# A change to a kernel

A Trainium2 kernel in raw Bass. Each change is traced through the code before it is run; then its result is given, and at the end why.

## The inputs

From the reference program:

~~~python
D_MODEL = 1024
BATCH = 1
SEQ = 512
DEPTH = 2
HEAD_DIM = 64
A_HEADS = 4
A_PATTERNS = ((128, 1), (512, 4), (2048, 16))
B_HEADS = 4
B_Q_RANK = 384
B_KV_RANK = 256
B_NOPE = 64
B_ROPE = 32
B_V = 64
C_Q_HEADS = 8
C_KV_HEADS = 2
GRID_W = 64
ROPE_THETA = 10000.0
REL_BUCKETS = 32
REL_MAX_DIST = 1024
D_FF = 4 * D_MODEL
Q_BLOCK = 128
EPS = 1e-6
NEG_BIG = -1e30
ALPHA = (2 * DEPTH) ** 0.25
BETA = (8 * DEPTH) ** -0.25
ADA_INIT = 0.1
A_W = A_HEADS * HEAD_DIM
IN_SIZES = (A_W, A_W, A_W,
            B_Q_RANK, B_KV_RANK, B_ROPE,
            C_Q_HEADS * HEAD_DIM, C_KV_HEADS * HEAD_DIM, C_KV_HEADS * HEAD_DIM)
IN_COLS = sum(IN_SIZES)
IN_SPLITS = tuple(int(v) for v in np.cumsum(IN_SIZES)[:-1])
MIX_OUT = A_W + B_HEADS * B_V + C_Q_HEADS * HEAD_DIM
kernel_name = 'hybrid_dilated_mla_axialgqa_encoder'
_drawn_inputs = setup_inputs
def setup_inputs(seed: int = 0) -> dict:
    key = jax.random.key(seed)
    ks = jax.random.split(key, 20)
    f32 = jnp.float32
    nrm = lambda k, shape, s: jax.random.normal(k, shape, f32) * s
    gain = lambda k, shape: 1.0 + 0.01 * jax.random.normal(k, shape, f32)
    return {
        'x': nrm(ks[0], (BATCH, SEQ, D_MODEL), 1.0),
        'c': nrm(ks[1], (BATCH, D_MODEL), 1.0),
        'w_ada': nrm(ks[2], (DEPTH, D_MODEL, 6 * D_MODEL), ADA_INIT * D_MODEL ** -0.5),
        'b_ada': nrm(ks[3], (DEPTH, 6 * D_MODEL), 0.01),
        'w_in': nrm(ks[4], (DEPTH, D_MODEL, IN_COLS), D_MODEL ** -0.5),
        'mla_q_norm': gain(ks[5], (DEPTH, B_Q_RANK)),
        'mla_w_uq': nrm(ks[6], (DEPTH, B_Q_RANK, B_HEADS * (B_NOPE + B_ROPE)), B_Q_RANK ** -0.5),
        'mla_kv_norm': gain(ks[7], (DEPTH, B_KV_RANK)),
        'mla_w_ukv': nrm(ks[8], (DEPTH, B_KV_RANK, B_HEADS * (B_NOPE + B_V)), B_KV_RANK ** -0.5),
        'gqa_q_norm': gain(ks[9], (DEPTH, HEAD_DIM)),
        'gqa_k_norm': gain(ks[10], (DEPTH, HEAD_DIM)),
        'rel_bias': nrm(ks[11], (REL_BUCKETS, A_HEADS), 0.5),
        'w_o': nrm(ks[12], (DEPTH, MIX_OUT, D_MODEL), BETA * MIX_OUT ** -0.5),
        'ln1_g': gain(ks[13], (DEPTH, D_MODEL)),
        'ln1_b': nrm(ks[14], (DEPTH, D_MODEL), 0.01),
        'w1': nrm(ks[15], (DEPTH, D_MODEL, D_FF), D_MODEL ** -0.5),
        'w2': nrm(ks[16], (DEPTH, D_FF, D_MODEL), BETA * D_FF ** -0.5),
        'ln2_g': gain(ks[17], (DEPTH, D_MODEL)),
        'ln2_b': nrm(ks[18], (DEPTH, D_MODEL), 0.01),
    }
def setup_inputs(seed=0):
    import zlib
    import numpy as np
    out = dict(_drawn_inputs(seed))
    spreads = {}
    factors = {'b_ada': 4.586,
     'mla_q_norm': 8.0,
     'mla_w_uq': 2.759,
     'mla_kv_norm': 8.0,
     'gqa_q_norm': 8.0,
     'gqa_k_norm': 8.0,
     'rel_bias': 3.589,
     'ln1_g': 3.778,
     'ln1_b': 3.781,
     'ln2_g': 3.9,
     'ln2_b': 3.82}
    for name, (base, spread) in spreads.items():
        noise = np.random.default_rng([zlib.crc32(name.encode()), seed]).standard_normal(out[name].shape)
        drawn = base * np.exp(spread * noise) if base else spread * noise
        out[name] = __import__('jax').numpy.asarray(drawn.astype(out[name].dtype))
    for name, factor in factors.items():
        out[name] = (out[name] * factor).astype(out[name].dtype)
    return out
~~~

## The kernel

This version passes the check below. Parts that the changes do not touch are left out, as marked.

~~~python
import concourse.bass as bass
from concourse import mybir
from contextlib import ExitStack
import numpy as np
D = 1024
S = 512
DEPTH = 2
P = 128
KT = D // P
TT = S // P
HD = 64
FF = 4 * D
# ... lines 13 to 35 left out
JOBS = [("lnp", 8, 0), ("lnq", 8, 0), ("cqa", 4, 0), ("cqkv", 4, 0), ("bcq", 4, 0), ("bckv", 4, 0),
        ("av", 4, 0), ("tc", 2, 2), ("tk", 1, 3), ("aqk", 4, 0), ("tkv", 1, 2), ("uq", 2, 2),
        ("uk", 2, 0), ("bv", 4, 0), ("adm", 2, 0), ("ad0", 2, 0),
        ("wo0", 0, 4), ("wo1", 0, 4), ("lnr", 8, 0), ("lns", 8, 0), ("w1", 4, 0)]
FIRST_LAYER_ONLY = ("ad0", "adm")
JOB = {name: i for i, (name, _, _) in enumerate(JOBS)}
CHAIN = [name for name, _, _ in JOBS if name not in FIRST_LAYER_ONLY]
EVICTS = {"bckv": "AAAA", "av": "AAAA", "tc": "AADD", "tk": "ADDD", "aqk": "AAAA", "tkv": "DDA", "uq": "AADD"}
READY = {"lnp": 8, "lnq": 8, "tc": 4, "tk": 4, "tkv": 3, "uq": 4, "uk": 2, "bv": 4, "lnr": 8, "lns": 8}
# ... lines 45 to 48 left out
B_LAYER = sum(READY.values())
HEADS = [("C", h) for h in range(8)] + [("A", h) for h in range(4)] + [("B", h) for h in range(4)]
NH = len(HEADS)
KV = [i // 4 if i < 8 else i - 6 for i in range(NH)]
NKV = KV[-1] + 1
UNITS = NH * TT
T_LAG, LO_LAG, PV_LAG = 3, 4, 6
# ... lines 56 to 64 left out
def a_at(l, name):
    return l * A_FIRST + sum(a for n, a, _ in JOBS[:JOB[name]] if l == 0 or n not in FIRST_LAYER_ONLY)
def relus_at(l, gm):
    mods = min(gm, 2) * WIDE + max(gm - 2, 0) if l == 0 else min(gm, 1) * WIDE
    return a_at(l, "w1") + 4 + 4 * gm + mods
def d_before(name):
    return sum(d for _, _, d in JOBS[:JOB[name]])
def ready_before(name):
    return sum(READY.get(n, 0) for n, _, _ in JOBS[:JOB[name]])
def trunk(nc, t_in, out, scratch):
    F32, F32R = mybir.dt.float32, mybir.dt.float32r
    ALU, ACT, AX = mybir.AluOpType, mybir.ActivationFunctionType, mybir.AxisListType
    with ExitStack() as ctx:
        usable = nc.sbuf_usable_end - nc.sbuf_base - 1024
        ctx.enter_context(nc.sbuf_tensor("arena", [P, usable // 4], F32))
# ... lines 80 to 133 left out
        vB = over("vB", [P, TT, 256], 38912)
# ... lines 135 to 146 left out
        krope = over("krope", [P, TT, ROPE], 92160)
        cst = over("cst", [P, TT, 640], 18432)
        rt1 = over("rt1", [P, 640], 28672)
        rt2 = over("rt2", [P, 640], 31232)
        rsq = over("rsq", [P, TT, 640], 45056)
        sq_cq = over("sq_cq", [P, TT, RQ], 55296)
        sq_ckv = over("sq_ckv", [P, TT, RKV], 61440)
        cqT_hi = over("cqT_hi", [P, 3, S], 45056, F32R)
        cqT_lo = over("cqT_lo", [P, 3, S], 51200, F32R)
        ckvT_hi = over("ckvT_hi", [P, 2, S], 57344, F32R)
        ckvT_lo = over("ckvT_lo", [P, 2, S], 61440, F32R)
        u_hi = over("u_hi", [P, 5, 512], 65536, F32R)
        u_raw = over("u_raw", [P, 5, 512], 75776)
        u_lo = over("u_lo", [P, 5, 512], 75776, F32R)
        cq = over("cq", [P, TT, RQ], 86016)
        lnrow = over("lnrow", [P, 2, D], 34816)
        lnx_g = nc.alloc_sbuf_tensor_at("lnx_g", [P, D], F32, offset=hT_at + 4 * 2 * S)
        lnx_b = nc.alloc_sbuf_tensor_at("lnx_b", [P, D], F32, offset=hT_at + 4 * KT * S + 4 * 2 * S)
        lnxrow = over("lnxrow", [P, 2, D], 0)
        h2_hi = over("h2_hi", [P, 2, 4, S], 0, F32R)
        h2_lo = over("h2_lo", [P, 2, 4, S], 16384, F32R)
        acc = over("acc", [P, TT, D], 43008)
        relu = over("relu", [P, 2, S], 59392)
        sqr = over("sqr", [P, 2, S], 63488)
        relb = over("relb", [32, 4, P], 0)
        rel = over("rel", [32, 4], 2048)
        onehot = over("onehot", [32, 1024], 4096)
        lncnt = over("lncnt", [P, 1024], 8192)
        frow = over("frow", [P, 4, 1024], 12288)
        bank = [ctx.enter_context(nc.psum_tensor(f"bank{i}", [P, 512], F32)) for i in range(8)]
# ... lines 177 to 187 stand in the diff
            return (ODD, EVEN, ODD) if u == 0 else (EVEN, ODD, EVEN)
        def ln_bank(job, k):
            return banks(JOB[job])[k // 2][:, 256 * (k % 2):256 * (k % 2) + 256]
        def pair_tmp(k):
            return tmp[:, (k % 4) // 2, 256 * (k % 2):256 * (k % 2) + 256]
        def pair_cols(p):
            return slice(256 * p, 256 * p + 256)
        def t_bank(u):
            return bank[(3, 4, 7)[u % 3]]
        def sem(name):
            return ctx.enter_context(nc.semaphore(name))
        c_in, rel_in, table_in, const_in, x_in, small_in, up_in, ln_in, lnx_in, ropec_in = map(
            sem, ("c_in", "rel_in", "table_in", "const_in", "x_in", "small_in", "up_in", "ln_in", "lnx_in",
                  "ropec_in"))
        slab_in = [sem(f"slab_in{i}") for i in range(RING)]
        ada_in = [sem(f"ada_in{i}") for i in range(2)]
        band_in = [sem(f"band_in{i}") for i in range(2)]
        band_out, stored = sem("band_out"), sem("stored")
        setup_pool, setup_dve, setup_act, setup_pe = map(sem, ("setup_pool", "setup_dve", "setup_act", "setup_pe"))
        slab_hi_done, slab_lo_done, slab_free = sem("slab_hi_done"), sem("slab_lo_done"), sem("slab_free")
        up_hi_done, up_lo_done = sem("up_hi_done"), sem("up_lo_done")
        ada_half, mod_ready = sem("ada_half"), sem("mod_ready")
        bank_ready, evac_act, evac_dve = sem("bank_ready"), sem("evac_act"), sem("evac_dve")
        aff_ready = sem("aff_ready")
        xhat_ready, xhat_high = sem("xhat_ready"), sem("xhat_high")
        x_ready = sem("x_ready")
        ht_ready = sem("ht_ready")
        csq_done, cms_done, crstd_done, c_roped = map(sem, ("csq_done", "cms_done", "crstd_done", "c_roped"))
        bms_done, brstd_done, kr_roped = sem("bms_done"), sem("brstd_done"), sem("kr_roped")
        wo_tile, ff_tile = sem("wo_tile"), sem("ff_tile")
# ... lines 218 to 236 left out
        def new_kv(i):
            return i == 0 or KV[i] != KV[i - 1]
# ... lines 239 to 255 left out
        def _(sp):
            sp.dma_start(c_col[:, 0, :], t_in["c_col"]).then_inc(c_in, 16)
            sp.dma_start(rel[:, :], t_in["rel_bias"]).then_inc(rel_in, 16)
            def ada_load(lay, col, half):
                src = t_in["w_ada"][lay, 512 * half:512 * half + 512, col].rearrange("(k p) n -> p k n", p=P)
                sp.dma_start(ada_w[:, half, :, :], src).then_inc(ada_in[half], 16)
                if half == 0:
                    sp.dma_start(ada_b[0:1, :], t_in["b_ada"][lay, :, col]).then_inc(ada_in[0], 16)
            sp.wait_ge(setup_pool, 1)
            for n in range(2 * AHEAD):
                if n >= 2:
                    sp.wait_ge(ada_half, n - 1)
                ada_load(0, slice(512 * (n // 2), 512 * (n // 2) + 512), n % 2)
                if n == 1:
                    sp.dma_start(onehot[:, :], t_in["onehot"]).then_inc(table_in, 16)
                    sp.dma_start(lncnt[:, :], t_in["lncnt"].broadcast_to([P, 1024])).then_inc(table_in, 16)
                if n == 3:
                    sp.dma_start(X[:, :, :], t_in["x"].rearrange("(t p) d -> p t d", p=P)).then_inc(x_in, 16)
                if n == 2 * AHEAD - 1:
                    sp.dma_start(ropeT[:, :, :], t_in["ropeT"]).then_inc(const_in, 16)
                    sp.dma_start(ropeK[:, :, :, :], t_in["ropeK"]).then_inc(const_in, 16)
            def slab(dst_slot, src, at):
                wait_apart(sp, slab_free, at)
                sp.dma_start(slab_raw[:, dst_slot, 0:src.shape[-1]], src).then_inc(slab_in[dst_slot], 16)
            for l in range(DEPTH):
                for i in range(PRE):
                    name, col, width = CHUNKS[i // 8]
                    k = i % 8
                    if name == "w_o":
                        k = WO_ORDER[k]
                    slab(i % RING, t_in[name][l, k * P:(k + 1) * P, col:col + width], l * SLABS + i + 1)
                    if i == 7:
                        wait_apart(sp, aff_ready, l * 2 + 1)
                        sp.dma_start(colpack[:, :], t_in["colpack"][l]).then_inc(small_in, 16)
# ... lines 290 to 298 stand in the diff
                            sp.wait_ge(ada_half, 2 * AHEAD + n - 1)
                            col = 512 * ADA_COLS[n // 2]
                            ada_load(0, slice(col, col + 512), n % 2)
                    if l == 0 and i != 55:
                        ada_loads()
                    if i == 55:
                        wait_apart(sp, slab_free, l * SLABS + RING + 8 * (A_QK + 1))
                        if l > 0:
                            sp.dma_start(lnx_g[:, :], t_in["ln_rows"][l, 0:1, :].broadcast_to([P, D])
                                         ).then_inc(lnx_in, 16)
                            sp.dma_start(lnx_b[:, :], t_in["ln_rows"][l, 1:2, :].broadcast_to([P, D])
                                         ).then_inc(lnx_in, 16)
                        sp.wait_ge(ada_half, 2 * (LAST_AT if l else AHEAD + 4))
                        for h in range(4):
                            if h >= 2:
                                wait_apart(sp, maxed, l * UNITS + 4 * (7 + h))
                            src = bass.AP(tensor=scratch.tensor, offset=scratch.offset + h * P * 1024 + 127,
                                          ap=[[1023, P], [1, 896]])
                            sp.dma_start(bands[h % 2][:, :], src).then_inc(band_in[h % 2], 16)
                        if l == 0:
                            sp.wait_ge(maxed, 48)
                            ada_loads()
                        if l > 0:
                            wait_apart(sp, head_ready, l * NH + 13)
                            for j in range(2):
                                sp.dma_start(lnxrow[:, j, :], t_in["ln_rows"][l, j:j + 1, :].broadcast_to([P, D])
                                             ).then_inc(lnx_in, 16)
                wait_apart(sp, y_ready, l * NH + NH)
                sp.dma_start(lnrow[:, 0, :], t_in["ln_rows"][l, 2:3, :].broadcast_to([P, D])).then_inc(ln_in, 16)
                sp.dma_start(lnrow[:, 1, :], t_in["ln_rows"][l, 3:4, :].broadcast_to([P, D])).then_inc(ln_in, 16)
                def w1_slabs(g, at, slot):
                    for k in range(8):
                        slab(slot + k, t_in["w1"][l, k * P:(k + 1) * P, bass.ds(g * 512, 512)], at + k)
                def w2_slabs(g, at, slots):
                    for slot in slots:
                        slab(slot, t_in["w2"][l, bass.ds(g * 512 + slot % 4 * P, P),
# ... lines 335 to 367 left out
            sp.dma_start(lnrow[:, 0, :], t_in["ln_last"][0:1, :].broadcast_to([P, D])).then_inc(ln_in, 16)
            sp.dma_start(lnrow[:, 1, :], t_in["ln_last"][1:2, :].broadcast_to([P, D])).then_inc(ln_in, 16)
# ... lines 370 to 382 left out
        def _(pool):
# ... lines 384 to 398 left out
            for l in range(DEPTH):
# ... lines 400 to 438 left out
                for u in range(UNITS):
# ... lines 440 to 446 left out
                    if l > 0 and u == AFFINE_FROM:
                        pool.wait_ge(bank_ready, l * B_LAYER + 16)
# ... lines 449 to 453 left out
                wait_apart(pool, bank_ready, l * B_LAYER + B_LAYER)
# ... lines 455 to 489 left out
        def _(act):
            act.wait_ge(c_in, 16)
            act.activation(c_col[:, 1, :], c_col[:, 0, :], ACT.Exp, scale=-1.0).then_inc(setup_act, 1)
            for b in range(AHEAD):
                act.wait_ge(mod_ready, b + 1)
                act.activation(mods[:, 4 * b:4 * b + 4], bank[b][:, 0:4], ACT.Copy,
# ... lines 496 to 501 left out
            for l in range(DEPTH):
# ... lines 503 to 507 left out
                def evac(dst, src, **kw):
                    act.activation(dst, src, ACT.Copy, **kw).then_inc(evac_act, 1)
                def ln_evac(job, which, k, l=l):
                    p = int(job in ("lnq", "lns"))
                    act.wait_ge(bank_ready, l * B_LAYER + ready_before(job) + k // 2 * 2 + 2)
# ... lines 513 to 519 left out
                    act.activation(pair_tmp(k), ln_bank(job, k), ACT.Identity, **move).then_inc(evac_act, 1)
# ... lines 521 to 551 left out
                def gates_evac():
                    for b in range(2):
                        act.wait_ge(mod_ready, AHEAD + 4 + b + 1)
                        evac(gate[:, 0, 512 * b:512 * b + 512], banks(JOB["ad0"])[b][:, :], bias=1.0)
                def mods_evac():
                    act.wait_ge(mod_ready, AHEAD + 4)
                    src = banks(JOB["adm"])[0]
                    evac(mods[:, 16:24], src[:, 0:8])
                    evac(mods[:, 24:32], src[:, 8:16], bias=1.0)
                if l == 0:
                    norm_entry("lnp", 0, 0, 384)
                for k in range(8):
                    ln_evac("lnq", 0, k)
                for i in range(8, 16):
                    split(i, 384)
                for k in range(6):
                    split(16 + k, 384)
                    if k == 1:
                        act.wait_ge(band_out, 16)
                        slab_job_done(C_QA)
                        for t in range(TT):
                            evac(cst[:, t, 0:384], banks(JOB["cqa"])[t][:, 0:384])
                act.wait_ge(up_in, l * 32 + 32)
                for j in range(5):
                    act.activation(u_hi[:, j, :], u_raw[:, j, :], ACT.Copy).then_inc(up_hi_done, 1)
                slab_job_done(C_QKV)
                for t in range(TT):
                    src = banks(JOB["cqkv"])[t]
                    act.activation(cst[:, t, 384:640], src[:, 0:256], ACT.Copy)
                    evac(vC[:, t, :], src[:, 256:384])
                act.wait_ge(evac_act, a_at(l, "bcq"))
# ... lines 583 to 589 left out
                for t in range(TT):
                    evac(cq[:, t, :], banks(JOB["bcq"])[t][:, 0:RQ])
                act.wait_ge(evac_act, a_at(l, "bckv"))
# ... lines 593 to 604 left out
                for t in range(TT):
                    src = banks(JOB["bckv"])[t]
                    act.activation(ckv[:, t, :], src[:, 0:RKV], ACT.Copy)
                    evac(krope[:, t, :], src[:, RKV:RKV + ROPE])
                act.wait_ge(evac_act, a_at(l, "av"))
# ... lines 610 to 621 left out
                for t in range(TT):
                    evac(vA[:, t, :], banks(JOB["av"])[t][:, 0:256])
                for b in range(2):
                    act.wait_ge(bank_ready, l * B_LAYER + ready_before("tc") + 2 + b + 1)
                    evac(qC[:, b, :], banks(JOB["tc"])[b][:, :])
                    split(42 + b, 512)
                act.wait_ge(bank_ready, l * B_LAYER + ready_before("tk") + 1)
                evac(kC[:, :], banks(JOB["tk"])[0][:, :])
                split(44, 512)
                for b in range(3):
                    act.wait_ge(bank_ready, l * B_LAYER + ready_before("tk") + b + 2)
                    act.activation(cqT_hi[:, b, :], banks(JOB["tk"])[1 + b][:, :], ACT.Copy,
# ... lines 634 to 639 left out
                for b in range(4):
                    evac(qkA[:, b, :], banks(JOB["aqk"])[b][:, :], scale=SC_A if b < 2 else 1.0)
                for b in range(2):
                    act.wait_ge(bank_ready, l * B_LAYER + ready_before("tkv") + b + 1)
                    act.activation(ckvT_hi[:, b, :], banks(JOB["tkv"])[b][:, :], ACT.Copy,
                                   scale=colpack[:, 35 + b:36 + b]).then_inc(bT_hi_done, 1)
                act.wait_ge(bank_ready, l * B_LAYER + ready_before("tkv") + 3)
                for h in range(4):
                    ins = act.activation(kB[64:96, h, :], banks(JOB["tkv"])[2][0:32, :], ACT.Copy)
                ins.then_inc(evac_act, 1)
                for k in range(6, 8):
                    split(48 + k, 512)
                for b in range(2):
                    act.wait_ge(bank_ready, l * B_LAYER + ready_before("uq") + b + 1)
                    src = banks(JOB["uq"])[b]
                    act.activation(qB[0:64, 2 * b, :], src[0:64, :], ACT.Copy, scale=SC_B)
                    evac(qB[0:64, 2 * b + 1, :], src[64:128, :], scale=SC_B)
                def v_src(i):
                    m, h = HEADS[i]
                    if m == "C":
                        return vC[:, :, 64 * (h // 4):64 * (h // 4) + 64]
                    return (vA if m == "A" else vB)[:, :, 64 * h:64 * h + 64]
                def prepare_k(i):
                    ks, ksrc, for_hi, _ = head_k(i)
                    for at, to in for_hi:
                        ins = act.activation(k_hi[to, ks, :], ksrc[at, :], ACT.Copy)
                    ins.then_inc(k_hi_done, 1)
                def prepare_q(i):
                    s, qs, at, _ = head_q(i)
                    act.activation(q_hi[at, s, :], qs[at, :], ACT.Copy).then_inc(head_hi, 1)
                act.wait_ge(bank_ready, l * B_LAYER + ready_before("uq") + 4)
                act.wait_ge(evac_act, a_at(l, "uk"))
                prepare_k(0)
                prepare_q(0)
                for b in range(2):
                    act.wait_ge(bank_ready, l * B_LAYER + ready_before("uk") + b + 1)
# ... lines 676 to 685 stand in the diff
                        m, _ = HEADS[s // TT]
                        act.wait_ge(maxed, l * UNITS + s + 1)
                        if s >= 4:
                            act.wait_ge(transposed, l * UNITS + s - 3)
                        src = prob[:, s % 4, :] if m == "A" else bank[s % 3][:, :]
# ... lines 691 to 696 stand in the diff
                    if 0 <= u < UNITS:
                        act.wait_ge(transposed, l * UNITS + u + 1)
                        half = u // 2
                        if half >= 2 and u % 2 == 0:
                            act.wait_ge(pv_done, l * (UNITS // 2) + half - 1)
                        act.activation(pt_hi[:, half % 2, :, (u % 2) * P:(u % 2) * P + P],
                                       t_bank(u)[:, :].rearrange("p (k q) -> p k q", k=TT), ACT.Copy
                                       ).then_inc(pt_hi_done, 1)
                    i = s // TT
                    if s % TT == 2 and 2 <= i:
                        j = i - 2
                        act.wait_ge(pv_done, l * (UNITS // 2) + 2 * (j + 1))
                        kt, hf = OUT_AT[j]
                        if (kt, hf) == (2, 0):
                            act.wait_ge(x_ready, l * 8 + 4)
                        act.activation(hT_hi[64 * hf:64 * hf + 64, kt, :], bank[6 - j % 2][0:64, :], ACT.Copy
                                       ).then_inc(y_hi_done, 1)
                    if s % TT == 0 and i + 1 < NH:
# ... lines 715 to 721 stand in the diff
                    if s % TT == 3 and i + 2 < NH and new_kv(i + 2):
                        act.wait_ge(scored, l * UNITS + 4 * (i + 1))
                        prepare_k(i + 2)
                for i in range(56, 64):
                    split(i, 512)
                    if l == 0 and i == 60:
                        gates_evac()
                norm_entry("lnr", 1, 64, 512, l, lambda t: norm_low(0, t))
                for k in range(8):
                    ln_evac("lns", 1, k)
                R0 = SLABS // RING
                ROUND = (PRE + 8) // RING
                for k in range(4):
                    act.wait_ge(slab_in[k], (l * R0 + (ROUND + 1)) * 16)
                    act.activation(slab_hi[:, k, :], slab_raw[:, k, :], ACT.Copy).then_inc(slab_hi_done, 1)
                act.wait_ge(slab_free, l * SLABS + RING + PRE + 8)
                for f in range(4):
                    if f >= 2:
                        act.wait_ge(h2_ready, l * 32 + f - 1)
                    act.activation(relu[:, f % 2, :], banks(JOB["w1"])[f][:, :], ACT.Relu).then_inc(evac_act, 1)
                def mod_evac(set_, dst, at):
                    act.wait_ge(mod_ready, at + 2)
                    if isinstance(dst, int):
                        for b in range(2):
                            evac(gate[:, dst, 512 * b:512 * b + 512], set_[3 - b][:, :], bias=1.0)
                    else:
                        evac(mods[:, dst], set_[3][:, 0:8])
                def mlp_step(gm, u, mod=None):
                    for k in range(4, 8):
                        act.wait_ge(slab_in[k], (l * R0 + gm * 2 + (ROUND + 1)) * 16)
# ... lines 752 to 756 left out
                    for f in range(4):
                        act.wait_ge(h2_ready, l * 32 + gm * 4 + (4 + f - 1 if f >= 2 else 4))
                        act.activation(relu[:, f % 2, :], ff_sets(u)[0][f][:, :], ACT.Relu).then_inc(evac_act, 1)
# ... lines 760 to 777 left out
                if l < DEPTH - 1:
                    norm_entry("lnp", 0, 0, 384, l + 1, lambda t: norm_low(1, t))
# ... lines 780 to 791 left out
        def _(dve):
# ... lines 793 to 809 left out
            for blk in range(AHEAD):
# ... lines 811 to 821 left out
                dve.tensor_tensor(frow[:, blk, 0:512], bank[6][:, :], lncnt[:, 0:512], ALU.add)
                dve.tensor_tensor(frow[:, blk, 512:1024], bank[7][:, :], lncnt[:, 512:1024], ALU.add
# ... lines 824 to 828 left out
            for l in range(DEPTH):
# ... lines 830 to 842 left out
                def ht_low(job, k, l=l):
                    p = int(job in ("lnq", "lns"))
                    dve.wait_ge(evac_act, a_at(l, job) + k + 1)
# ... lines 846 to 863 left out
                if l == 0:
                    for k in range(4):
                        split(k, 384)
                    ht_low("lnp", 0)
                    for k in range(4):
                        ht_low("lnp", k + 1)
                        split(4 + k, 384)
                    for k in range(5, 8):
                        ht_low("lnp", k)
                for k in range(8):
                    ht_low("lnq", k)
# ... lines 875 to 924 left out
                dve.wait_ge(evac_act, a_at(l, "bckv") + 4)
# ... lines 926 to 942 left out
                for b in range(2, 4):
                    dve.wait_ge(bank_ready, l * B_LAYER + ready_before("tc") + b - 1)
# ... lines 945 to 947 left out
                for b in range(3):
                    dve.wait_ge(bT_hi_done, l * 5 + b + 1)
                    dve.scalar_tensor_tensor(out=cqT_lo[:, b, :], in0=banks(JOB["tk"])[1 + b][:, :],
                                             scalar=colpack[:, 32 + b:33 + b], in1=f32(cqT_hi[:, b, :]),
# ... lines 952 to 958 left out
                for j in range(5):
                    dve.tensor_tensor(u_lo[:, j, :], u_raw[:, j, :], f32(u_hi[:, j, :]), ALU.subtract
# ... lines 961 to 966 left out
                for b in range(2):
                    dve.wait_ge(bT_hi_done, l * 5 + 3 + b + 1)
                    dve.scalar_tensor_tensor(out=ckvT_lo[:, b, :], in0=banks(JOB["tkv"])[b][:, :],
                                             scalar=colpack[:, 35 + b:36 + b], in1=f32(ckvT_hi[:, b, :]),
# ... lines 971 to 973 left out
                for b in range(2):
                    dve.wait_ge(bank_ready, l * B_LAYER + ready_before("uq") + 2 + b + 1)
                    ins = dve.tensor_tensor(tmp[:, b, :], banks(JOB["uq"])[2 + b][:, :], ropeT[:, b, :], ALU.mult)
                    ins.then_inc(evac_dve, 1)
                def rope_of_q(h):
                    if h == 0:
                        dve.wait_ge(evac_dve, l * D_LAYER + d_before("uk"))
# ... lines 981 to 984 left out
                def v_src(i):
# ... lines 986 to 988 left out
                    return (vA if m == "A" else vB)[:, :, 64 * h:64 * h + 64]
# ... lines 990 to 994 left out
                def prepare_q(i):
                    s, qs, at, to = head_q(i)
                    dve.wait_ge(head_hi, l * NH + i + 1)
# ... lines 998 to 1001 left out
                for s in range(ATT_STEPS):
                    if s < UNITS:
# ... lines 1004 to 1007 left out
                        if m == "A":
# ... lines 1009 to 1012 left out
                            dve.tensor_tensor_reduce(prob[:, s % 4, :], bank[s % 3][:, :],
                                                     bands[h % 2][:, 384 - P * qt:896 - P * qt], -1.0, 3.0e38,
                                                     ALU.add, ALU.min, smax[:, s % 4, 0:1]).then_inc(maxed, 1)
                        else:
                            dve.tensor_reduce(smax[:, s % 4, 0:1], bank[s % 3][:, :], AX.X, ALU.max, negate=True
# ... lines 1018 to 1035 left out
                    if s % TT == 3 and 2 <= i:
                        j = i - 2
                        dve.wait_ge(y_hi_done, l * NH + j + 1)
                        kt, hf = OUT_AT[j]
                        dve.tensor_tensor(hT_lo[64 * hf:64 * hf + 64, kt, :], bank[6 - j % 2][0:64, :],
                                          f32(hT_hi[64 * hf:64 * hf + 64, kt, :]), ALU.subtract).then_inc(y_ready, 1)
                    if s % TT == 1 and i + 1 < NH:
                        prepare_q(i + 1)
                    if s % TT == 0 and 1 <= i and i + 1 < NH and new_kv(i + 1):
                        prepare_k(i + 1)
                    if s % TT == 3 and i < NH and new_kv(i):
# ... lines 1047 to 1094 left out
                dve.wait_ge(evac_act, a_at(l, "ad0"))
# ... lines 1096 to 1116 left out
                dve.wait_ge(evac_act, a_at(l, "wo0"))
                dve.wait_ge(slab_free, l * SLABS + RING + 56)
                gated[0] = d_before("wo0")
                for t in range(TT):
                    residual(banks(JOB["wo0"])[t], 0, t, 0)
                dve.wait_ge(wo_tile, l * 2 + 1)
                for t in range(2):
                    residual(banks(JOB["wo1"])[t], 0, t, 1)
# ... lines 1125 to 1127 left out
                norm_exit(0, "lnr", 64, 512, lambda t: banks(JOB["wo1"])[t],
                          lambda: dve.wait_ge(wo_tile, l * 2 + 2),
                          lambda: dve.wait_ge(slab_free, l * SLABS + RING + 64), l)
                for k in range(8):
                    ht_low("lns", k)
# ... lines 1133 to 1136 left out
                def square_relu(u, f, at):
                    dve.wait_ge(evac_act, at)
# ... lines 1139 to 1149 left out
                for f in range(4):
                    square_relu(0, f, a_at(l, "w1") + f + 1)
# ... lines 1152 to 1210 left out
                dve.wait_ge(evac_act, relus_at(l, 1))
# ... lines 1212 to 1226 left out
                if l < DEPTH - 1:
                    dve.wait_ge(evac_act, relu_at)
# ... lines 1229 to 1255 left out
                if l < DEPTH - 1:
# ... lines 1257 to 1263 left out
                    norm_exit(1, "lnp", 0, 384, lambda t: ff_bank(t, 1), lambda: ff_done(3), all_done, l + 1)
# ... lines 1265 to 1297 left out
        def _(pe):
# ... lines 1299 to 1306 left out
            for b in range(AHEAD):
                pe.wait_ge(setup_dve, 2 + b)
                pe.matmul(bank[6][:, :], relb[:, b, :], onehot[:, 0:512], start=True, stop=True)
                pe.matmul(bank[7][:, :], relb[:, b, :], onehot[:, 512:1024], start=True, stop=True
                          ).then_inc(setup_pe, 1)
                pe.wait_ge(ada_half, 2 * b + 2)
                mod_cols(bank[b], ada_sum[:, b, :])
            pe.wait_ge(setup_dve, 2 + AHEAD)
            pe.wait_ge(setup_act, 1 + AHEAD)
            for l in range(DEPTH):
                def free_after(job):
                    prev = CHAIN[CHAIN.index(job) - 1]
                    a, d = a_at(l, prev), l * D_LAYER + d_before(prev)
                    if a:
                        pe.wait_ge(evac_act, a)
                    if d:
                        pe.wait_ge(evac_dve, d)
                def bank_free(job, b):
                    prev = CHAIN[CHAIN.index(job) - 2]
                    if b < len(EVICTS[prev]):
                        nth = EVICTS[prev][:b + 1].count(EVICTS[prev][b])
                        if EVICTS[prev][b] == "A":
                            pe.wait_ge(evac_act, a_at(l, prev) + nth)
                        else:
                            pe.wait_ge(evac_dve, l * D_LAYER + d_before(prev) + nth)
                def three(dst, a_hi, a_lo, w_hi, w_lo, first, last):
                    pe.matmul(dst, a_hi, w_hi, start=first, stop=False)
                    pe.matmul(dst, a_hi, w_lo, start=False, stop=False)
                    return pe.matmul(dst, a_lo, w_hi, start=False, stop=last)
# ... lines 1336 to 1338 left out
                def by_token(set_, slot, width, a_hi, a_lo, first, last):
                    for t in range(TT):
                        ins = three(set_[t][:, 0:width], a_hi[:, t * P:(t + 1) * P], a_lo[:, t * P:(t + 1) * P],
                                    slab_hi[:, slot, 0:width], slab_lo[:, slot, 0:width], first, last)
                    ins.then_inc(slab_free, 1)
                def by_column(set_, slot, a_hi, a_lo, first, last):
                    for c in range(4):
                        ins = three(set_[c][:, :], slab_hi[:, slot, c * P:(c + 1) * P],
                                    slab_lo[:, slot, c * P:(c + 1) * P], a_hi, a_lo, first, last)
                    ins.then_inc(slab_free, 1)
                def transpose_x(job, which, ks, l=l):
                    p = int(job in ("lnq", "lns"))
                    for k in ks:
                        if p and k % 2 == 0:
                            pe.wait_ge(evac_act, a_at(l, "lns" if which else "lnq") - 8 + k + 2)
# ... lines 1354 to 1359 left out
                        ins.then_inc(bank_ready, 1)
# ... lines 1361 to 1370 left out
                def first_chunk():
                    for p in range(2):
                        pe.wait_ge(evac_dve, l * D_LAYER - (0 if p else 2)) if l else None
                        for k in range(8):
# ... lines 1375 to 1377 left out
                            for t in (2 * p, 2 * p + 1):
                                ins = three(banks(JOB["cqa"])[t][:, 0:384], hT_hi[:, k, t * P:(t + 1) * P],
# ... lines 1380 to 1383 left out
                            elif k == 6:
                                transpose_x("lnq", 0, range(4))
                        if p == 0:
                            transpose_x("lnq", 0, range(4, 8))
                def wo_second():
                    free_after("wo1")
                    for p in range(2):
                        for k in range(8):
# ... lines 1392 to 1394 left out
                            for t in (2 * p, 2 * p + 1):
                                ins = three(banks(JOB["wo1"])[t][:, :], hT_hi[:, kt, t * P:(t + 1) * P],
# ... lines 1397 to 1400 left out
                            if p == 1:
                                ins.then_inc(slab_free, 1)
                                if k == 5:
                                    free_after("lnr")
                                    transpose_x("lnr", 1, range(8))
                def first_group():
                    def columns(p, ks, cs):
                        for k in ks:
# ... lines 1409 to 1411 left out
                            for c in cs:
                                ins = three(banks(JOB["w1"])[c][:, pair_cols(p)], slab_hi[:, k, c * P:(c + 1) * P],
# ... lines 1414 to 1417 left out
                    pe.wait_ge(evac_dve, l * D_LAYER + d_before("wo1") + 2)
                    columns(0, range(3), (0, 1))
                    pe.wait_ge(evac_dve, l * D_LAYER + d_before("wo1") + 4)
                    columns(0, range(3), (2, 3))
                    columns(0, range(3, 7), range(4))
                    transpose_x("lns", 1, range(4))
                    columns(0, range(7, 8), range(4))
                    transpose_x("lns", 1, range(4, 8))
                    columns(1, range(8), range(4))
                def gates_job():
                    for b in range(2):
                        pe.wait_ge(ada_half, 2 * (AHEAD + 4 + b) + 2)
                        pe.matmul(banks(JOB["ad0"])[b][:, :], ones[:, :], ada_sum[:, b, :], start=True, stop=True
                                  ).then_inc(mod_ready, 1)
                def mods_job(b):
                    pe.wait_ge(exped, UNITS - 2)
                    pe.wait_ge(ada_half, 2 * (AHEAD + b) + 2)
                    mod_cols(banks(JOB["adm"])[0], ada_sum[:, b, :], 4 * b)
                if l == 0:
                    transpose_x("lnp", 0, range(8))
# ... lines 1438 to 1443 left out
                for b in (2, 3, 0, 1):
# ... lines 1445 to 1449 left out
                    ins.then_inc(bank_ready, 1)
                for b in range(4):
                    bank_free("tk", b)
                    for t in range(TT):
                        if b == 1:
                            pe.wait_ge(cq_scaled, l * TT + t + 1)
                        src = cst[:, t, 512:640] if b == 0 else cq[:, t, (b - 1) * P:b * P]
                        ins = pe.transpose(banks(JOB["tk"])[b][:, t * P:(t + 1) * P], src, ident[:, :])
                    ins.then_inc(bank_ready, 1)
                for k in range(8):
                    slab_ready(l * SLABS + 8 * A_QK + k + 1)
                    for c in range(4):
                        if k == 0:
                            bank_free("aqk", c)
                        ins = three(banks(JOB["aqk"])[c][:, :], slab_hi[:, k, c * P:(c + 1) * P],
                                    slab_lo[:, k, c * P:(c + 1) * P], hT_hi[:, k, :], hT_lo[:, k, :], k == 0, k == 7)
                    ins.then_inc(slab_free, 1)
                pe.wait_ge(kr_roped, l + 1)
                for b in range(3):
                    bank_free("tkv", b)
                    for t in range(TT):
                        if b == 0:
                            pe.wait_ge(ckv_scaled, l * TT + t + 1)
                        w = P if b < 2 else ROPE
                        src = ckv[:, t, b * P:b * P + P] if b < 2 else krope[:, t, :]
                        ins = pe.transpose(banks(JOB["tkv"])[b][0:w, t * P:(t + 1) * P], src, ident[:, :])
                    ins.then_inc(bank_ready, 1)
                pe.wait_ge(up_hi_done, l * 5 + 5)
                pe.wait_ge(up_lo_done, l * 5 + 5)
                pe.wait_ge(evac_dve, l * D_LAYER + d_before("tk") + 3)
# ... lines 1480 to 1504 stand in the diff
                    i, qt = divmod(u, TT)
                    m, _ = HEADS[i]
                    if qt == 0:
                        pe.wait_ge(head_ready, l * NH + i + 1)
                    if u >= 3:
                        pe.wait_ge(exped, l * UNITS + u - 2)
                    dst = bank[u % 3][:, :]
                    q = slice(qt * P, qt * P + P)
                    s, ks = i % 2, KV[i] % 2
                    if m == "B":
                        ins = three(dst, q_hi[0:96, s, q], q_lo[0:96, s, q], k_hi[0:96, ks, :], k_lo[0:96, ks, :],
                                    True, True)
                    else:
                        at = head_q(i)[2] if m == "A" else slice(0, P)
                        pe.matmul(dst, q_hi[:, s, q], k_hi[:, ks, :], start=True, stop=False)
# ... lines 1520 to 1530 stand in the diff
                        pe.wait_ge(normed, l * UNITS + u + 1)
                        if u >= 3:
                            pe.wait_ge(pt_ready, l * UNITS + u - 2)
                        for k in range(TT):
                            ins = pe.transpose(t_bank(u)[:, k * P:(k + 1) * P], prob[:, u % 4, k * P:(k + 1) * P],
                                               ident[:, :])
                        ins.then_inc(transposed, 1)
                    half, odd = divmod(s - PV_LAG, 2)
                    if 0 <= half < UNITS // 2:
                        i = half // 2
                        if not odd:
                            pe.wait_ge(pt_ready, l * UNITS + 2 * half + 2)
                            pe.wait_ge(v_ready, l * NKV + KV[i] + 1)
                            if half % 2 == 0 and i >= 2:
                                pe.wait_ge(y_ready, l * NH + i - 1)
                        dst = bank[6 - i % 2][0:64, (half % 2) * 256:(half % 2) * 256 + 256]
                        vs, ps = KV[i] % 2, half % 2
                        for k in (2 * odd, 2 * odd + 1):
                            ins = three(dst, v_hi[:, vs, k, :], v_lo[:, vs, k, :], pt_hi[:, ps, k, :], pt_lo[:, ps, k, :],
                                        k == 0, k == TT - 1)
                        if odd:
                            ins.then_inc(pv_done, 1)
                def wo_first():
                    free_after("wo0")
                    pe.wait_ge(y_ready, l * NH + NH - 1)
                    for k in range(8):
                        if k == 7:
                            pe.wait_ge(y_ready, l * NH + NH)
                        slab_ready(l * SLABS + 8 * WO0 + k + 1)
                        by_token(banks(JOB["wo0"]), k, 512, hT_hi[:, WO_ORDER[k], :], hT_lo[:, WO_ORDER[k], :],
                                 k == 0, k == 7)
                        if l == 0 and k == 6:
                            pe.wait_ge(evac_act, a_at(l, "ad0"))
# ... lines 1564 to 1567 left out
                wait_apart(pe, evac_act, a_at(l, "w1"))
                def w2_half(set_, gm, u, j, at, mod=None, more=False):
                    for f in range(4):
                        slab_ready(at + f + 1)
                        for t in range(TT):
                            if mod is not None and f == 0 and t == 2:
                                pe.wait_ge(evac_act, mod)
                            ins = three(set_[t][:, :], h2_hi[:, u, f, t * P:(t + 1) * P],
# ... lines 1576 to 1578 left out
                def mlp_step(gm, u, relu_at, mod=None, wide=False, more=False):
# ... lines 1580 to 1589 left out
                    pe.wait_ge(evac_act, relu_at + 4)
# ... lines 1591 to 1607 left out
                def last_group(tiles, j, f):
                    slot = 4 * j + f
                    slab_ready(l * SLABS + SLABS - 8 + slot + 1)
                    for t in tiles:
                        ins = three(ff_bank(t, j)[:, :], h2_hi[:, 1, f, t * P:(t + 1) * P],
# ... lines 1613 to 1624 left out
                if l < DEPTH - 1:
                    for f in range(4):
                        last_group((2, 3), 0, f)
                    for f in range(4):
                        last_group((2, 3), 1, f)
                        if f == 1:
                            pe.wait_ge(evac_dve, l * D_LAYER + D_LAST + 4)
                            transpose_x("lnp", 0, range(8), l + 1)
# ... lines 1633 to 1664 left out
def kernel(x, c, w_ada, b_ada, w_in, mla_q_norm, mla_w_uq, mla_kv_norm, mla_w_ukv, gqa_q_norm, gqa_k_norm,
           rel_bias, w_o, ln1_g, ln1_b, w1, w2, ln2_g, ln2_b):
# ... lines 1667 to 1678 left out
    arrays = {
        "x": g(x)[0], "c_col": g(c).reshape(KT, P).T, "w_ada": g(w_ada), "b_ada": g(b_ada)[:, None, :],
        "w_in": g(w_in), "w_o": g(w_o), "w1": g(w1), "w2": g(w2),
        "w_uq": g(mla_w_uq)[:, :, uq_cols], "w_ukv": g(mla_w_ukv)[:, :, ukv_cols],
# ... lines 1683 to 1692 left out
    t_in, maps = {}, {}
    for name, a in arrays.items():
        a = np.ascontiguousarray(a)
        maps[f"in_{name}"] = a
        t_in[name] = nc.dram_tensor(f"in_{name}", a.shape, mybir.dt.from_np(a.dtype), kind="ExternalInput").ap()
    out = nc.dram_tensor("out_x", (S, D), mybir.dt.float32, kind="ExternalOutput").ap()
    scratch = nc.dram_tensor("bias_rows", (4, P, 1024), mybir.dt.float32).ap()
    trunk(nc, t_in, out, scratch)
    r = run_bass_kernel_spmd(nc, [maps], core_ids=[0])
    return r.results[0]["out_x"][None]
~~~

## The check

Each version is built for the chip and then run in the instruction-level simulator with its race detector on. The run must end, and the outputs must be finite and agree with the reference within bounds. A version can fail by a data race, a semaphore race, a deadlock, NaN or inf, wrong values, a read of memory that it has not written, or a refusal by the build. The simulator fills memory that was never written with NaN and refuses most reads of bytes that still belong to an earlier tile.

## Change 1, to the kernel above

~~~diff
--- before.py
+++ after.py
@@ -177,11 +177,12 @@
         LOW, HIGH = bank[:4], bank[4:]
         EVEN = [bank[i] for i in (0, 1, 4, 5)]
         ODD = [bank[i] for i in (2, 3, 6, 7)]
-        SETS = {"lnp": LOW, "lnq": LOW, "ad0": bank[:2], "adm": [bank[1]],
-                "bv": [bank[i] for i in (6, 7, 4, 5)], "wo0": ODD, "wo1": EVEN, "lnr": ODD, "lns": ODD, "w1": EVEN}
+        SETS = {"lnp": LOW, "lnq": LOW, "ad0": bank[:2], "adm": [bank[1]], "wo0": ODD, "wo1": EVEN, "lnr": ODD, "lns": ODD, "w1": EVEN}
         def banks(job):
             name = JOBS[job][0]
             return SETS[name] if name in SETS else LOW if CHAIN.index(name) % 2 else HIGH
+        def value_bank(t):
+            return bank[6 - t // 2][:, 256 * (t % 2):256 * (t % 2) + 256]
         def ff_bank(t, j):
             return (ODD if j else EVEN)[t]
         def ff_sets(u):
@@ -290,9 +291,9 @@
                         sp.dma_start(growrow[:, :], t_in["growrow"][l].broadcast_to([P, 256])).then_inc(small_in, 16)
                         sp.dma_start(ropeC[:, :, :, :], t_in["ropeC"]).then_inc(ropec_in, 16)
                     if i == 9:
-                        sp.dma_start(u_raw[:, 0:3, :], t_in["w_uq"][l].rearrange("(k p) n -> p k n", p=P)
+                        sp.dma_start(u_raw[:, 2:5, :], t_in["w_uq"][l].rearrange("(k p) n -> p k n", p=P)
                                      ).then_inc(up_in, 16)
-                        sp.dma_start(u_raw[:, 3:5, :], t_in["w_ukv"][l].rearrange("(k p) n -> p k n", p=P)
+                        sp.dma_start(u_raw[:, 0:2, :], t_in["w_ukv"][l].rearrange("(k p) n -> p k n", p=P)
                                      ).then_inc(up_in, 16)
                     def ada_loads(i=i):
                         for n in ADA_LOADS.get(i, ()):
@@ -676,10 +677,7 @@
                     src = banks(JOB["uk"])[b]
                     act.activation(kB[0:64, 2 * b, :], src[0:64, :], ACT.Copy)
                     evac(kB[0:64, 2 * b + 1, :], src[64:128, :])
-                for t in range(TT):
-                    act.wait_ge(bank_ready, l * B_LAYER + ready_before("bv") + t + 1)
-                    evac(vB[:, t, :], banks(JOB["bv"])[t][:, 0:256])
-                act.wait_ge(evac_act, a_at(l, "adm"))
+                act.wait_ge(evac_act, a_at(l, "bv"))
                 act.wait_ge(evac_dve, l * D_LAYER + d_before("wo0"))
                 for s in range(ATT_STEPS):
                     if s < UNITS:
@@ -691,6 +689,10 @@
                         act.activation(prob[:, s % 4, :], src, ACT.Exp, bias=smax[:, s % 4, 0:1],
                                        scale=-1.0 if m == "A" else 1.0, accum_out=smax[:, s % 4, 1:2]
                                        ).then_inc(exped, 1)
+                    if s in (1, 2):
+                        act.wait_ge(bank_ready, l * B_LAYER + ready_before("bv") + 2 * s)
+                        for t in (2 * s - 2, 2 * s - 1):
+                            evac(vB[:, t, :], value_bank(t))
                     if l == 0 and s == UNITS + 5:
                         mods_evac()
                     u = s - T_LAG
@@ -715,7 +717,7 @@
                         if i >= 1:
                             act.wait_ge(scored, l * UNITS + 4 * i)
                         prepare_q(i + 1)
-                    if s % TT == 2 and i < NH and new_kv(i):
+                    if s % TT == (2 if i else 3) and i < NH and new_kv(i):
                         if i >= 2:
                             act.wait_ge(pv_done, l * (UNITS // 2) + 2 * (i - 1))
                         act.activation(v_hi[:, KV[i] % 2, :, :], v_src(i), ACT.Copy).then_inc(v_hi_done, 1)
@@ -1480,25 +1482,26 @@
                 for c in range(4):
                     bank_free("uq", c)
                     for k in range(3):
-                        ins = three(banks(JOB["uq"])[c][:, :], u_hi[:, k, c * P:(c + 1) * P],
-                                    u_lo[:, k, c * P:(c + 1) * P], cqT_hi[:, k, :], cqT_lo[:, k, :], k == 0, k == 2)
+                        ins = three(banks(JOB["uq"])[c][:, :], u_hi[:, 2 + k, c * P:(c + 1) * P],
+                                    u_lo[:, 2 + k, c * P:(c + 1) * P], cqT_hi[:, k, :], cqT_lo[:, k, :], k == 0, k == 2)
                     ins.then_inc(bank_ready, 1)
                 pe.wait_ge(evac_dve, l * D_LAYER + d_before("tkv") + 2)
                 for c in range(2):
                     for k in range(2):
-                        ins = three(banks(JOB["uk"])[c][:, :], u_hi[:, 3 + k, c * P:(c + 1) * P],
-                                    u_lo[:, 3 + k, c * P:(c + 1) * P], ckvT_hi[:, k, :], ckvT_lo[:, k, :],
+                        ins = three(banks(JOB["uk"])[c][:, :], u_hi[:, k, c * P:(c + 1) * P],
+                                    u_lo[:, k, c * P:(c + 1) * P], ckvT_hi[:, k, :], ckvT_lo[:, k, :],
                                     k == 0, k == 1)
                     ins.then_inc(bank_ready, 1)
-                pe.wait_ge(evac_act, a_at(l, "uq"))
-                for t in range(TT):
-                    if t >= 2:
-                        pe.wait_ge(evac_act, a_at(l, "uk") + t - 1)
-                    for k in range(2):
-                        ins = three(banks(JOB["bv"])[t][:, 0:256], ckvT_hi[:, k, t * P:(t + 1) * P],
-                                    ckvT_lo[:, k, t * P:(t + 1) * P], u_hi[:, 3 + k, 256:512], u_lo[:, 3 + k, 256:512],
-                                    k == 0, k == 1)
-                    ins.then_inc(bank_ready, 1)
+                def values_job():
+                    pe.wait_ge(evac_act, a_at(l, "uq"))
+                    for t in range(TT):
+                        if t >= 2:
+                            pe.wait_ge(evac_act, a_at(l, "uk") + 2)
+                        for k in range(2):
+                            ins = three(value_bank(t), ckvT_hi[:, k, t * P:(t + 1) * P],
+                                        ckvT_lo[:, k, t * P:(t + 1) * P], u_hi[:, k, 256:512],
+                                        u_lo[:, k, 256:512], k == 0, k == 1)
+                        ins.then_inc(bank_ready, 1)
                 pe.wait_ge(evac_act, a_at(l, "uk"))
                 pe.wait_ge(evac_dve, l * D_LAYER + d_before("wo0"))
                 def score(u):
@@ -1520,11 +1523,13 @@
                         ins = pe.matmul(dst, q_hi[at, s, q], k_lo[at, ks, :], start=False, stop=True)
                     ins.then_inc(scored, 1)
                 for s in range(ATT_STEPS):
+                    if s == 3:
+                        values_job()
                     if s < UNITS:
                         score(s)
                     elif l == 0 and s < UNITS + 4:
                         mods_job(s - UNITS)
-                    if s == T_LAG:
+                    if s == PV_LAG:
                         pe.wait_ge(evac_act, a_at(l, "adm"))
                     u = s - T_LAG
                     if 0 <= u < UNITS:
~~~

### Trace

1. Hunks in order.
- Set table: `bv` loses its four banks (6, 7, 4, 5). `value_bank(t)` gives bank 6 halves for t=0,1 and bank 5 halves for t=2,3.
- SP loads: `w_uq` goes to `u_raw[:, 2:5]` and `w_ukv` to `u_raw[:, 0:2]`, both on `up_in`.
- ACT before attention: the four `vB` evictions go, and the self-wait becomes `a_at(l, "bv")`.
- ACT in attention: at s=1 and s=2 it waits for `bank_ready` and evicts two value blocks each.
- ACT `v_hi` for head 0 moves from s=2 to s=3.
- PE: `uq` reads u slots 2..4, `uk` slots 0..1. The value matmuls become `values_job()`.
- PE loop: `values_job()` runs at s=3 before `score(3)`. The wait for `a_at(l, "adm")` moves from s=3 to s=6.

2. Slots of u. Is each weight read where it is now stored? `w_uq` has three 128-row blocks (rank 384) and fills 2, 3, 4; `uq` reads `2 + k`, k=0..2. `w_ukv` has two blocks and fills 0, 1; `uk` reads `k` and the values read `u_hi[:, k, 256:512]`. The split loops run over all j in 0..4 after `up_in >= l*32+32`, so both DMAs have landed whichever finishes first. PE waits for all five `up_hi_done` and `up_lo_done` before `uq`. The weights agree with their readers.

3. Bank owners before the values. In CHAIN, `tkv` is index 10 (HIGH), `uq` 11 (LOW), `uk` 12 (HIGH). Hence `tkv` used banks 4, 5, 6 and `uk` uses 4, 5.
- t=0,1 write bank 6, last held by the krope transpose. Its eviction is the last `tkv` ACT count, and `pe.wait_ge(evac_act, a_at(l, "uq"))` includes it.
- t=2,3 write bank 5, last held by `uk` c=1. That is the second `uk` count, and `a_at(l, "uk") + 2` waits for exactly it. The old `+ t - 1` gave +1 and +2 for separate banks; +2 from t=2 is right for shared bank 5.

4. Two groups now share a bank. Does the second `start=True` spoil the first? Per the Trainium skill's PSUM page, `first_mm` clears has_written bits over the bank and leaves data alone. Group t=0 has issued both its k trips before t=1 starts, and matmuls complete in program order, so nothing later accumulates into t=0. The widths are 256 fp32 each, together one 2 KiB bank.

5. Collision of the eviction with PE. ACT at s=1 waits `bank_ready` at base+2, which is both halves of bank 6; PE may then be writing bank 5. At s=2 it waits base+4, both halves of bank 5. PE is then on `score(3)` in bank 0 and the transpose in bank 3. The separate banks keep these accesses apart.

6. Could ACT and PE wait on each other? ACT s=0 needs `maxed` 1, s=1 needs `maxed` 2 and then the first two values. PE runs scores 0, 1, 2; the `exped` wait begins only at u=3. It then enters `values_job()` before `score(3)`. Its waits want ACT counts through `uk` only, which ACT produced before its loop. ACT s=2 needs `maxed` 3, from score 2, already issued. So values need no progress from ACT s≥1. `score(3)` needs `exped` 1, given at ACT s=0. The order is acyclic.

7. New self-wait on ACT: `a_at(l, "bv")` counts everything through `uk`'s two evictions, all issued above it. It is reachable in both layers; for l=1 the first-layer-only jobs are not counted inside the layer.

8. Count order on `evac_act`: bv 4 at s=1,2, then adm 2 at s=UNITS+5, then ad0 2. The JOBS order is the same, so later thresholds keep their meaning. `bank_ready` order is uq, uk, bv, then lnr, also unchanged.

9. The moved PE wait. Transposes start at s=3 on banks 3, 4, 7. Bank 3 was `uq` c=3, covered by `d_before("wo0")`. Bank 4 was `uk` c=0, covered by the `uk`+2 wait inside `values_job()`. Bank 7 was `tk` b=3, whose DVE copy is covered by `d_before("tk") + 3`. Values no longer touch bank 7. At s=6 the first PV matmul writes bank 6, and `if s == PV_LAG` waits for all four value evictions first. Bank 5 is first written by PV for head 1, still later. The moved wait sits ahead of its real consumer.

10. Readers of `vB`. ACT reads it only for B heads, i=12 onwards. Is that same-engine read ordered after the eviction's completion? PE at s=6 waits for those counts, later raises `pv_done`, and ACT waits for `pv_done` at `2 * (i - 1)` before each `v_hi` with i≥2. That closes the chain. `mods_evac` is far later and touches other bytes.

11. `v_hi` at s=3. PE needs `v_ready` at s=6. ACT at s=3 first waits for `transposed` 1, which needs `normed` 1. DVE's low half of v sits at the end of its s=3 step. If the norm of unit 0 were produced by DVE only in step 4, a cycle would form. Those lines are left out; the PE lag of 3 and prob ring of 4 suggest an earlier producer, but this rests on an unseen place. No printed line shows the cycle.

12. Overlays. Values now read `ckvT_hi` and `ckvT_lo` (57344..65536), u_hi slots 0,1 (65536..69632) and u_lo slots 0,1 (75776..79872) while attention steps 0..2 run. Among the writes in those steps: prob slots 0..2, `q_hi` slot 1 and smax. The addresses of these buffers are left out. `pt_hi` for u=0 and `v_hi` are written at ACT s=3, after the s=2 wait for base+4, hence after every values matmul. DVE's low parts follow their high parts. Bands are loaded after `aqk` by a wait that does not cover `uq`, so they already had to avoid u. Prob and q slot 1 remain unverified. The slot swap has a use only if something covers the old slots 3,4, which fits with attention buffers lying above slot 1.

13. `vB` at 38912..43008 is written later than before; `lnrow` (34816..43008) loads only after `y_ready` for the last head. Printed overlays do not clash.

14. Weighing. Every printed bank handoff, count and wait closes. The riskiest new access is the PV or transpose write after the value banks, closed by `if s == PV_LAG` and the `a_at(l, "uk") + 2` wait. The residual risk is a race over the unprinted addresses of prob and q slot 1. The forecast is a pass.

Verdict before the run: it passes the check (chance of passing: 77 in 100).

### Result

The version passed the check.

## Why change 1 passed

A near version failed with a data race:

~~~text
PsumBankConflict: PSUM bank conflict (core 0): Activation READ(bank6) and the earlier PE WRITE(bank6) both use PSUM bank 6, partitions 0-31, and nothing orders them: the earlier instruction is PE instruction #742 and engine Activation is only synchronized with PE instructions through #736.
Prior Instruction I-9059 :  PE Matmult out=[dt.float32@bank6_set+256:[[512, 128], [1, 256]]] in=[dt.float32r@u_hi_108_set+768:[[2560, 128], [1, 256]], dt.float32r@ckvT_lo_107_set+640:[[1024, 128], [1, 128]]] start_tensor_calc=False stop_tensor_calc=True tile_size=(128, 128) tile_position=(0, 0)  update:S[bank_ready]++1
[cut]
~~~

From that version to this one:

~~~diff
--- before.py
+++ after.py
@@ -691,6 +691,6 @@
                                        ).then_inc(exped, 1)
                     if s in (1, 2):
+                        act.wait_ge(bank_ready, l * B_LAYER + ready_before("bv") + 2 * s)
                         for t in (2 * s - 2, 2 * s - 1):
-                            act.wait_ge(bank_ready, l * B_LAYER + ready_before("bv") + t + 1)
                             evac(vB[:, t, :], value_bank(t))
                     if l == 0 and s == UNITS + 5:
~~~

The easiest place to break is the shared bank. `value_bank(t)` puts t=0,1 in the two halves of bank 6 and t=2,3 in those of bank 5, so an eviction of one half can meet PE still writing the other. The line that prevents this is `act.wait_ge(bank_ready, l * B_LAYER + ready_before("bv") + 2 * s)` ahead of the pair: s=1 waits for base+2, s=2 for base+4.

The near version waited for `+ t + 1` inside the loop, so t=0 was read at base+1. Its message names PE #742, writing `bank6_set+256` with `u_hi` +768 and `ckvT_lo` +640. That is t=1, k=1, the matmul that raises `bank_ready` to base+2. Each t issues six matmuls, so Activation, synchronized through #736, knew only of t=0's last one. The read of bank 6 was therefore unordered against t=1.

The deciding rule comes from the message: both accesses use bank 6, partitions 0-31, and nothing orders them. The Trainium skill's PSUM page agrees, guarding by bank and quadrant even for disjoint columns. On the PE side, `a_at(l, "uq")`, `a_at(l, "uk") + 2` and the wait at `PV_LAG` cover the handoffs before and after the values.

On a chip. No chip run of this version is shown, and a pass in the simulator leaves that open.

The trace in hindsight. The forecast was right. Step 5 decided it: the eviction at s=1 waits for both halves of bank 6, the one at s=2 for both halves of bank 5, which is exactly what the near version lacked. Step 14 named the PV or transpose write after the value banks as riskiest; the near run broke at the eviction. Step 11's producer of `normed` and step 12's addresses of prob and q slot 1 rested on left-out lines, and step 12's remark on the bands was an inference. The pass settles in the simulator that no cycle arises at s=3 and no race was reported on those buffers.

To carry over. When outputs that had a PSUM bank each are packed two to a bank in the same quadrants, and the writer does not wait for the read of the first half before it starts the second, check that the reader of the first half waits for the writer's last matmul into the second half, not only for its own half.
